# A change to a kernel

A Trainium2 kernel in Tile. Each change is traced through the code before it is run; then its result is given, and at the end why.

## The inputs

From the reference program:

~~~python
D_MODEL = 2048
BATCH = 1
SEQ = 256
DEPTH = 2
CHUNK = 64
N_META = 16
Q_BLOCK = 128
N_MIXERS = 2
RMS_EPS = 1e-6
DA_HEADS = 8
DA_HEAD_DIM = D_MODEL // (2 * DA_HEADS)
DA_V_DIM = 2 * DA_HEAD_DIM
ROPE_THETA = 500000.0
ROPE_DIM = DA_HEAD_DIM // 4
POOL_WINDOWS = (2, 4, 8, 16)
POOL_GROUPS = len(POOL_WINDOWS)
POOL_GROUP_DIM = D_MODEL // POOL_GROUPS
N_ATTN_LAYERS = (DEPTH + 1) // 2
N_POOL_LAYERS = DEPTH // 2
kernel_name = "hybrid_diffattn_pool_streaming_trunk"
_drawn_inputs = setup_inputs
def setup_inputs(seed: int = 0) -> dict:
    key = jax.random.key(seed)
    ks = jax.random.split(key, 16)
    D = D_MODEL
    f = jnp.float32
    nrm = jax.random.normal
    return {
        "x": nrm(ks[0], (BATCH, SEQ, D), f),
        "meta_tokens": nrm(ks[1], (N_META, D), f),
        "pre_norm_g": 1.0 + 0.05 * nrm(ks[2], (DEPTH, D), f),
        "post_norm_g": 1.0 + 0.05 * nrm(ks[3], (DEPTH, D), f),
        "attn_w_in": nrm(ks[4], (N_ATTN_LAYERS, D, 4 * D), f) * D ** -0.5,
        "attn_w_out": nrm(ks[5], (N_ATTN_LAYERS, D, D), f) * D ** -0.5,
        "attn_lambda_q1": 0.1 * nrm(ks[6], (N_ATTN_LAYERS, DA_HEAD_DIM), f),
        "attn_lambda_k1": 0.1 * nrm(ks[7], (N_ATTN_LAYERS, DA_HEAD_DIM), f),
        "attn_lambda_q2": 0.1 * nrm(ks[8], (N_ATTN_LAYERS, DA_HEAD_DIM), f),
        "attn_lambda_k2": 0.1 * nrm(ks[9], (N_ATTN_LAYERS, DA_HEAD_DIM), f),
        "attn_subln_g": 1.0 + 0.05 * nrm(ks[10], (N_ATTN_LAYERS, DA_V_DIM), f),
        "pool_w_in": nrm(ks[11], (N_POOL_LAYERS, D, 2 * D), f) * D ** -0.5,
        "pool_w_group": nrm(ks[12], (N_POOL_LAYERS, POOL_GROUPS, POOL_GROUP_DIM, POOL_GROUP_DIM), f) * POOL_GROUP_DIM ** -0.5,
        "pool_scale": 1.0 + 0.1 * nrm(ks[13], (N_POOL_LAYERS, D), f),
        "pool_w_out": nrm(ks[14], (N_POOL_LAYERS, D, D), f) * D ** -0.5,
    }
def setup_inputs(seed=0):
    import zlib
    import numpy as np
    out = dict(_drawn_inputs(seed))
    spreads = {}
    factors = {}
    for name, (base, spread) in spreads.items():
        noise = np.random.default_rng([zlib.crc32(name.encode()), seed]).standard_normal(out[name].shape)
        drawn = base * np.exp(spread * noise) if base else spread * noise
        out[name] = __import__('jax').numpy.asarray(drawn.astype(out[name].dtype))
    for name, factor in factors.items():
        out[name] = (out[name] * factor).astype(out[name].dtype)
    return out
~~~

## The kernel

This version passes the check below.

~~~python
import math
from contextlib import ExitStack
import numpy as np
import concourse.bass as bass
import concourse.tile as tile
from concourse import mybir
from concourse._compat import with_exitstack
F32 = mybir.dt.float32
F32R = mybir.dt.float32r
AF = mybir.ActivationFunctionType
ALU = mybir.AluOpType
AX = mybir.AxisListType
P = 128
D = 2048
KT = D // P
SEQ = 256
NMETA = 16
L = SEQ + NMETA
CHUNK = 64
NH = 8
DH = 128
ROPE = 32
THETA = 500000.0
EPS = 1e-6
WINDOWS = (2, 4, 8, 16)
LAM_INIT = 0.8 - 0.6 * math.exp(-0.3 * 0)
SCALE = DH ** -0.5
MASKED = -3.0e38
CW = 2048
TOK = ((0, 16), (16, 144), (144, 272))
WIN = (0, 16, 144)
C_PRE0, C_PRE1, C_POST0, C_SCALE, C_SUB, C_LAM, C_END = 0, 16, 32, 48, 64, 66, 70
@with_exitstack
def trunk(ctx: ExitStack, tc: tile.TileContext, hT, small, gpost1, rope, w_in, w_out, p_in, p_grp, p_out, out):
    nc = tc.nc
    dve, act, pool, pe = nc.vector, nc.scalar, nc.gpsimd, nc.tensor
    const = ctx.enter_context(tc.tile_pool(name="const", bufs=1))
    wpool = ctx.enter_context(tc.tile_pool(name="wpool", bufs=3))
    base = ctx.enter_context(tc.tile_pool(name="base", bufs=1))
    psum = ctx.enter_context(tc.tile_pool(name="psum", bufs=8, space=bass.MemoryType.PSUM))
    def bank(name):
        return psum.tile([P, 512], F32, tag="bank", name=name)
    chunks = []
    for h in range(NH):
        for t in (2 * h, 2 * h + 1, 16 + 2 * h, 17 + 2 * h, 32 + 2 * h, 33 + 2 * h):
            chunks.append(w_in[t])
    chunks += [w_in[48 + t] for t in range(KT)]
    chunks += [w_out[t] for t in range(KT)]
    order1 = []
    for t in range(KT):
        order1.append(("u", t))
        if t in (7, 10, 14):
            order1.append(("m", (7, 10, 14).index(t)))
    order1 += [("g", 0), ("m", 3)] + [("g", t) for t in range(1, KT)]
    for kind, t in order1:
        chunks.append(p_in[t] if kind == "u" else p_in[16 + t] if kind == "g" else p_grp[t])
    chunks += [p_out[t] for t in range(KT)]
    NCH = len(chunks)
    raw, halves = {}, {}
    def load(i, parts=1):
        if i >= NCH or i in raw:
            return
        t = wpool.tile([P, CW], F32, tag="raw", name=f"raw{i}", bufs=2)
        w = CW // parts
        for q in range(parts):
            nc.sync.dma_start(t[:, q * w:(q + 1) * w], chunks[i][:, q * w:(q + 1) * w])
        raw[i] = t
    def split(i, parts=1, lo=None, dst=None):
        if i >= NCH or i in halves:
            return
        load(i, parts)
        if dst is None:
            hi = wpool.tile([P, CW], F32R, tag="hi", name=f"hi{i}")
            lw = wpool.tile([P, CW], F32R, tag="lo", name=f"lo{i}")
        else:
            hi, lw = dst
        w = CW // parts
        for q in range(parts):
            s = slice(q * w, (q + 1) * w)
            act.copy(hi[:, s], raw[i][:, s])
            (lo or dve).tensor_tensor(out=lw[:, s], in0=raw[i][:, s], in1=hi.bitcast(F32)[:, s], op=ALU.subtract)
        halves[i] = (hi, lw)
    cur = [0]
    def fold(f, o):
        n = KT * L // 2
        while n >= L:
            dve.tensor_tensor(out=o if n == L else f[:, 0:n], in0=f[:, 0:n], in1=f[:, n:2 * n], op=ALU.add)
            n //= 2
    def take(ahead=True):
        i = cur[0]
        cur[0] += 1
        split(i)
        if ahead:
            split(i + 1)
            load(i + 2)
        return halves[i]
    def mm3(o, wh, wl, xh, xl, first, last):
        pe.matmul(o, wh, xh, start=first, stop=False)
        pe.matmul(o, wh, xl, start=False, stop=False)
        pe.matmul(o, wl, xh, start=False, stop=last)
    def busy(n):
        ps = bank("busy")
        for _ in range(n):
            pe.matmul(ps[:, 0:P], ones, ones, start=True, stop=True)
    sp = const.tile([P, C_END], F32, name="sp")
    nc.sync.dma_start(sp, small)
    rp = const.tile([P, 2, L], F32, name="rp")
    ident = const.tile([P, P], F32, name="ident")
    pool.memset(ident, 0.0)
    pool.affine_select(out=ident, in_=ident, pattern=[[-1, P]], compare_op=ALU.not_equal, fill=1.0,
                       base=0, channel_multiplier=1)
    ones = const.tile([P, P], F32, name="ones")
    pool.memset(ones, 1.0)
    warm = const.tile([P, 1], F32, name="warm")
    act.square(warm, ones[:, 0:1])
    ones_r = const.tile([P, P], F32R, name="ones_r")
    pool.tensor_copy(ones_r, ones)
    mhalf = const.tile([P, 3], F32, name="mhalf")
    pool.memset(mhalf, -0.5)
    rcol0 = const.tile([P, 3], F32, name="rcol0")
    lamc = const.tile([P, 1], F32, name="lamc")
    class Norm:
        def __init__(self, sq, name, r=None, more=None):
            self.pb = bank(f"rms_{name}")
            v = self.mean(sq, name, EPS)
            if more is not None:
                v = self.mean(more, name + "b", v)
            self.r = r if r is not None else const.tile([P, 3], F32, tag="nr", name=f"r_{name}")
            pool.tensor_tensor(out=self.r, in0=v, in1=mhalf, op=ALU.pow)
        def mean(self, sq, name, plus):
            c = 505 if isinstance(plus, float) else 508
            for j in range(3):
                self.last = pe.matmul(self.pb[:, c + j:c + j + 1], sq[:, WIN[j]:WIN[j] + P], ones[:, 0:1], start=True, stop=True)
            v = const.tile([P, 3], F32, tag="nv", name=f"v_{name}", bufs=2)
            if isinstance(plus, float):
                dve.tensor_scalar(out=v, in0=self.pb[:, c:c + 3], scalar1=1.0 / D, scalar2=plus, op0=ALU.mult, op1=ALU.add)
            else:
                dve.scalar_tensor_tensor(out=v, in0=self.pb[:, c:c + 3], scalar=1.0 / D, in1=plus, op0=ALU.mult, op1=ALU.add)
            return v
        def spread(self):
            for j, (a, b) in enumerate(TOK):
                pe.matmul(self.pb[:, a:b], self.r[:, j:j + 1].broadcast_to([P, P]), ident[:, 0:b - a], start=True, stop=True)
            return self.pb[:, 0:L]
    r0 = const.tile([P, L], F32, name="r0")
    xh = base.tile([P, KT, L], F32R, tag="xh", name="xh")
    xl = base.tile([P, KT, L], F32R, tag="xl", name="xl")
    oh = base.tile([P, KT, L], F32R, tag="oh", name="oh")
    ol = base.tile([P, KT, L], F32R, tag="ol", name="ol")
    on = base.tile([P, KT, L], F32, tag="big", name="on")
    busy(9)
    x0 = ExitStack()
    xp = x0.enter_context(tc.tile_pool(name="xp", bufs=1))
    xr = xp.tile([P, KT, L], F32, name="xr")
    raw01 = xp.tile([P, 2, CW], F32, name="raw01")
    sq0 = const.tile([P, L], F32, tag="sq", name="sq0")
    XC = (1, 1, 2, 4, 4, 2, 2)
    w01 = w_in.rearrange("c p f -> p c f")
    raw2 = wpool.tile([P, CW], F32, tag="raw", name="raw2", bufs=2)
    raw[0], raw[1], raw[2] = raw01[:, 0, :], raw01[:, 1, :], raw2
    a = 0
    for g, n in enumerate(XC):
        nc.sync.dma_start(xr[:, a:a + n, :], hT[:, a:a + n, :])
        nc.sync.dma_start(raw01[:, :, a * P:(a + n) * P], w01[:, 0:2, a * P:(a + n) * P])
        a += n
        if 2 <= g < 6:
            q = slice((g - 2) * 512, (g - 1) * 512)
            nc.sync.dma_start(raw2[:, q], chunks[2][:, q])
    load(3, 2)
    nc.sync.dma_start(rp, rope)
    for i in range(3):
        halves[i] = (wpool.tile([P, CW], F32R, tag="hi", name=f"hi{i}"), wpool.tile([P, CW], F32R, tag="lo", name=f"lo{i}"))
    acc0 = [bank(f"pq{i}") for i in range(5)]
    def split_part(i, s, lo):
        hi, lw = halves[i]
        act.copy(hi[:, s], raw[i][:, s])
        lo.tensor_tensor(out=lw[:, s], in0=raw[i][:, s], in1=hi.bitcast(F32)[:, s], op=ALU.subtract)
    def run_part(i, a, n):
        for k in range(a, a + n):
            mm3(acc0[i][:, 0:L], halves[i][0][:, k * P:(k + 1) * P], halves[i][1][:, k * P:(k + 1) * P],
                xh[:, k, :], xl[:, k, :], k == 0, k == KT - 1)
    a = 0
    for gi, n in enumerate(XC):
        s = slice(a * P, (a + n) * P)
        for k in range(a, a + n):
            g = sp[:, C_PRE0 + k:C_PRE0 + k + 1]
            t = act.activation(xh[:, k, :], xr[:, k, :], AF.Copy, scale=g)
            dve.scalar_tensor_tensor(out=xl[:, k, :], in0=xr[:, k, :], scalar=g, in1=xh.bitcast(F32)[:, k, :],
                                     op0=ALU.mult, op1=ALU.subtract)
            if k == a:
                split_part(0, s, dve)
                split_part(1, s, pool if gi else dve)
        for i in range(2):
            run_part(i, a, n)
        if gi >= 3:
            split_part(2, slice((gi - 3) * 512, (gi - 2) * 512), dve)
            run_part(2, 4 * (gi - 3), 4)
        a += n
    with tc.issue_after(t.ins):
        split(3, 4)
    xf = xr.rearrange("p k t -> p (k t)")
    for q in range(4):
        s = slice(4 * q * L, 4 * (q + 1) * L)
        with tc.issue_after(t.ins):
            act.square(xf[:, s], xf[:, s])
    run_part(3, 0, KT)
    split(4)
    fold(xf, sq0)
    load(5)
    load(6)
    split(5)
    run_part(4, 0, KT // 2)
    norm0 = Norm(sq0, "pre0", rcol0)
    run_part(4, KT // 2, KT // 2)
    split(6, lo=pool)
    dve.tensor_copy(r0, norm0.spread())
    dve.tensor_tensor(out=rp[:, 0, :], in0=rp[:, 0, :], in1=r0, op=ALU.mult)
    dve.tensor_tensor(out=rp[0:ROPE, 1, :], in0=rp[0:ROPE, 1, :], in1=r0[0:ROPE, :], op=ALU.mult)
    x0.close()
    l0 = ExitStack()
    att = l0.enter_context(tc.tile_pool(name="att", bufs=1))
    ssb = att.tile([P, NH, L], F32, name="ssb")
    lp = const.tile([P, 2], F32, name="lp")
    dve.tensor_tensor(out=lp, in0=sp[:, C_LAM:C_LAM + 2], in1=sp[:, C_LAM + 2:C_LAM + 4], op=ALU.mult)
    psl = bank("psl")
    pe.matmul(psl[:, 0:2], ones, lp, start=True, stop=True)
    le = const.tile([P, 2], F32, name="le")
    act.activation(le, psl[:, 0:2], AF.Exp)
    dve.scalar_tensor_tensor(out=lamc, in0=le[:, 0:1], scalar=LAM_INIT, in1=le[:, 1:2], op0=ALU.add, op1=ALU.subtract)
    sub = const.tile([P, 2], F32, name="sub")
    dve.tensor_scalar(out=sub, in0=sp[:, C_SUB:C_SUB + 2], scalar1=1.0 - LAM_INIT, scalar2=None, op0=ALU.mult)
    def proj(ps, n0, n1, rh, rl):
        wh, wl = take()
        for k in range(KT):
            mm3(ps[:, 0:n1 - n0], wh[:, k * P:(k + 1) * P], wl[:, k * P:(k + 1) * P],
                rh[:, k, n0:n1], rl[:, k, n0:n1], k == 0, k == KT - 1)
    SWAP = [(i + ROPE // 2) % ROPE for i in range(ROPE)]
    class Head:
        pass
    def qk_evac(hd, i, ps):
        dve.tensor_tensor(out=hd.qk[:, i, :], in0=ps[:, 0:L], in1=rp[:, 0, :], op=ALU.mult)
        dve.stream_shuffle(hd.sw[:, i, :], ps[0:ROPE, 0:L], SWAP)
    def qk_split(hd, s):
        dve.tensor_tensor(out=hd.sw[:, s, :], in0=hd.sw[:, s, :],
                          in1=rp[0:ROPE, 1:2, :].broadcast_to([ROPE, 2, L]), op=ALU.mult)
        dve.tensor_tensor(out=hd.qk[0:ROPE, s, :], in0=hd.qk[0:ROPE, s, :], in1=hd.sw[:, s, :], op=ALU.add)
        act.copy(hd.qkh[:, s, :], hd.qk[:, s, :])
        dve.tensor_tensor(out=hd.qkl[:, s, :], in0=hd.qk[:, s, :], in1=hd.qkh.bitcast(F32)[:, s, :], op=ALU.subtract)
    def v_evac(hd, j, ps):
        act.copy(hd.vT[:, j, :], ps[:, 0:L])
    vA = att.tile([96, 256], F32R, name="vA")
    tA = att.tile([96, L], F32R, name="tA")
    pool.memset(vA.bitcast(F32), 0.0)
    pool.memset(tA.bitcast(F32), 0.0)
    def v_turn(hd):
        pA, pB = bank(f"vA{hd.h}"), bank(f"vB{hd.h}")
        for j in range(2):
            pe.transpose(pB[:, j * P:(j + 1) * P], hd.vT[:, j, 16:144], ident)
            pe.transpose(pB[:, 256 + j * P:256 + (j + 1) * P], hd.vT[:, j, 144:272], ident)
            pe.transpose(pA[:, j * P:(j + 1) * P], hd.vT[:, j, 0:P], ident)
        hd.vh = att.tile([P, 2, 256], F32R, name=f"vh{hd.h}", tag="vh")
        hd.vl = att.tile([P, 2, 256], F32R, name=f"vl{hd.h}", tag="vl")
        for j in range(2):
            r = rcol0[:, j + 1:j + 2]
            act.activation(hd.vh[:, j, :], pB[:, 256 * j:256 * j + 256], AF.Copy, scale=r)
            dve.scalar_tensor_tensor(out=hd.vl[:, j, :], in0=pB[:, 256 * j:256 * j + 256], scalar=r,
                                     in1=hd.vh.bitcast(F32)[:, j, :], op0=ALU.mult, op1=ALU.subtract)
        r = rcol0[0:NMETA, 0:1]
        for o in (0, 32):
            act.activation(vA[o:o + NMETA, :], pA[0:NMETA, 0:256], AF.Copy, scale=r)
        dve.scalar_tensor_tensor(out=vA[64:64 + NMETA, :], in0=pA[0:NMETA, 0:256], scalar=r,
                                 in1=vA.bitcast(F32)[0:NMETA, :], op0=ALU.mult, op1=ALU.subtract)
    def scores(hd):
        h = hd.h
        hd.a = []
        for b, (q0, q1) in enumerate(TOK):
            nk, nq = q1, q1 - q0
            if b == 0:
                ps = bank(f"s{h}_0")
                pe.matmul(ps[:, 0:64], hd.qm.rearrange("p m t k -> p (m t k)"),
                          hd.qs[:, :, 2:4, 0:NMETA].rearrange("p t m k -> p m t k"), start=True, stop=True)
                s0 = att.tile([NMETA, 2, NMETA], F32, name=f"s0_{h}", tag="s0")
                for m in range(2):
                    c, r = 32 * m, 64 * m
                    dve.tensor_copy(s0[:, m, :], ps[r:r + NMETA, c:c + NMETA])
                    dve.tensor_tensor(out=s0[:, m, :], in0=s0[:, m, :], in1=ps[r:r + NMETA, c + NMETA:c + 2 * NMETA], op=ALU.add)
                    dve.tensor_tensor(out=s0[:, m, :], in0=s0[:, m, :], in1=ps[r + 32:r + 32 + NMETA, c:c + NMETA], op=ALU.add)
                S = [s0[:, m, :] for m in range(2)]
            else:
                pss = [bank(f"s{h}_{b}_{m}") for m in range(2)] if b == 2 else [bank(f"s{h}_{b}")] * 2
                off = [0, 0 if b == 2 else 256]
                S = []
                for m in range(2):
                    o = pss[m][:, off[m]:off[m] + nk]
                    qs, ks = slice(q0, q0 + P), slice(0, nk)
                    pe.matmul(o, hd.qkh[:, m, qs], hd.qkh[:, 2 + m, ks], start=True, stop=False)
                    pe.matmul(o, hd.qkh[:, m, qs], hd.qkl[:, 2 + m, ks], start=False, stop=False)
                    pe.matmul(o, hd.qkl[:, m, qs], hd.qkh[:, 2 + m, ks], start=False, stop=True)
                    S.append(o)
            mx = att.tile([P, 2], F32, name=f"mx{h}_{b}", tag=f"mx{b}")
            if b == 0:
                dve.reduce_max(mx[0:nq, :], s0, axis=AX.X)
            elif b == 2:
                for m in range(2):
                    dve.memset(pss[m][0:CHUNK, nk - CHUNK:nk], MASKED)
                    dve.reduce_max(mx[:, m:m + 1], S[m], axis=AX.X)
            else:
                two = pss[0].rearrange("p (m k) -> p m k", m=2)
                dve.memset(two[0:CHUNK, :, nk - CHUNK:nk], MASKED)
                dve.reduce_max(mx[0:nq, :], two[0:nq, :, 0:nk], axis=AX.X)
            dve.tensor_scalar(out=mx[0:nq, :], in0=mx[0:nq, :], scalar1=-SCALE, scalar2=None, op0=ALU.mult)
            e = att.tile([P, 2, nk], F32, name=f"e{h}_{b}", tag=f"e{b}")
            z = att.tile([P, 2], F32, name=f"z{h}_{b}", tag=f"z{b}")
            for m in range(2):
                act.activation(e[0:nq, m, :], S[m], AF.Exp, bias=mx[0:nq, m:m + 1], scale=SCALE, accum_out=z[0:nq, m:m + 1])
            dve.reciprocal(z[0:nq, :], z[0:nq, :])
            dve.tensor_tensor(out=z[0:nq, 1:2], in0=z[0:nq, 1:2], in1=lamc[0:nq, :], op=ALU.mult)
            act.activation(e[0:nq, 1, :], e[0:nq, 1, :], AF.Copy, scale=z[0:nq, 1:2])
            A = att.tile([P, max(nk, P)], F32, name=f"a{h}_{b}", tag=f"a{b}")
            dve.scalar_tensor_tensor(out=A[0:nq, 0:nk], in0=e[0:nq, 0, :], scalar=z[0:nq, 0:1], in1=e[0:nq, 1, :],
                                     op0=ALU.mult, op1=ALU.subtract)
            hd.a.append(A)
    def a_turn(hd):
        h = hd.h
        pA, pB = bank(f"aA{h}"), bank(f"aB{h}")
        pe.transpose(pB[:, 256:384], hd.a[2][:, 144:272], ident)
        pe.transpose(pB[:, 0:128], hd.a[1][:, 16:144], ident)
        pe.transpose(pB[:, 128:256], hd.a[2][:, 16:144], ident)
        pe.transpose(pA[0:NMETA, 0:16], hd.a[0][0:NMETA, 0:NMETA], ident[0:NMETA, 0:NMETA])
        pe.transpose(pA[:, 16:144], hd.a[1][:, 0:P], ident)
        pe.transpose(pA[:, 144:272], hd.a[2][:, 0:P], ident)
        hd.th = att.tile([P, 384], F32R, name=f"th{h}", tag="th")
        hd.tl = att.tile([P, 384], F32R, name=f"tl{h}", tag="tl")
        act.copy(hd.th, pB[:, 0:384])
        dve.tensor_tensor(out=hd.tl, in0=pB[:, 0:384], in1=hd.th.bitcast(F32), op=ALU.subtract)
        for o in (0, 64):
            act.copy(tA[o:o + NMETA, :], pA[0:NMETA, 0:L])
        dve.tensor_tensor(out=tA[32:32 + NMETA, :], in0=pA[0:NMETA, 0:L], in1=tA.bitcast(F32)[0:NMETA, :], op=ALU.subtract)
    def values(hd):
        h = hd.h
        hd.sq = att.tile([P, 2, L], F32, name=f"sq{h}", tag="e2")
        for j in range(2):
            s = slice(j * P, (j + 1) * P)
            po = bank(f"o{h}_{j}")
            pe.matmul(po[:, 0:L], vA[:, s], tA, start=True, stop=False)
            mm3(po[:, 16:272], hd.vh[:, 0, s], hd.vl[:, 0, s], hd.th[:, 0:256], hd.tl[:, 0:256], False, False)
            mm3(po[:, 144:272], hd.vh[:, 1, s], hd.vl[:, 1, s], hd.th[:, 256:384], hd.tl[:, 256:384], False, True)
            act.square(hd.sq[:, j, :], po[:, 0:L])
            act.activation(on[:, 2 * h + j, :], po[:, 0:L], AF.Copy, scale=sub[:, j:j + 1])
        dve.tensor_tensor(out=hd.sq[:, 0, :], in0=hd.sq[:, 0, :], in1=hd.sq[:, 1, :], op=ALU.add)
        hd.sh = att.tile([P, 2, L], F32R, name=f"sh{h}", tag="sh")
        act.copy(hd.sh[:, 0, :], hd.sq[:, 0, :])
        dve.tensor_tensor(out=hd.sh[:, 1, :], in0=hd.sq[:, 0, :], in1=hd.sh.bitcast(F32)[:, 0, :], op=ALU.subtract)
    def sums(hd):
        ps = bank(f"sn{hd.h}")
        pe.matmul(ps[:, 0:L], ones_r, hd.sh[:, 0, :], start=True, stop=False)
        pe.matmul(ps[:, 0:L], ones_r, hd.sh[:, 1, :], start=False, stop=True)
        dve.tensor_scalar(out=ssb[:, hd.h, :], in0=ps[:, 0:L], scalar1=1.0 / (2 * DH), scalar2=EPS, op0=ALU.mult, op1=ALU.add)
    def silu_gate(g):
        hd = heads[g // 2]
        ps = bank(f"pg{g}")
        proj(ps, 0, L, xh, xl)
        gs = att.tile([P, L], F32, name=f"gs{g}", tag="gs", bufs=2)
        dve.tensor_tensor(out=gs, in0=ps[:, 0:L], in1=r0, op=ALU.mult)
        act.activation(gs, gs, AF.Silu)
        return gs
    def gate(g, gs):
        dve.tensor_tensor(out=on[:, g, :], in0=on[:, g, :], in1=ssb[:, g // 2, :], op=ALU.mult)
        dve.tensor_tensor(out=on[:, g, :], in0=on[:, g, :], in1=gs, op=ALU.mult)
        act.copy(oh[:, g, :], on[:, g, :])
        dve.tensor_tensor(out=ol[:, g, :], in0=on[:, g, :], in1=oh.bitcast(F32)[:, g, :], op=ALU.subtract)
    heads = [Head() for _ in range(NH)]
    cur[0] = 5
    split(7, lo=pool)
    gates = {}
    for slot in range(NH * 6 + KT):
        if slot < NH * 6:
            h, i = divmod(slot, 6)
            hd = heads[h]
            if i == 0:
                hd.h = h
                hd.qk = att.tile([P, 4, L], F32, name=f"qk{h}", tag="qk")
                hd.qs = att.tile([P, 2, 4, L], F32R, name=f"qs{h}", tag="qs")
                hd.qkh, hd.qkl = hd.qs[:, 0], hd.qs[:, 1]
                hd.qm = att.tile([P, 2, 2, 32], F32R, name=f"qm{h}", tag="qm")
                hd.sw = att.tile([ROPE, 4, L], F32, name=f"sw{h}", tag="sw")
                hd.vT = att.tile([P, 2, L], F32, name=f"vT{h}", tag="vT")
            if slot < 5:
                ps = acc0[slot]
            else:
                ps = bank(f"pq{slot}")
                proj(ps, 0, L, xh, xl)
            if slot == 7:
                scores(heads[0])
                v_turn(heads[0])
            if i < 4:
                qk_evac(hd, i, ps)
                if i % 2:
                    qk_split(hd, slice(i - 1, i + 1))
                if i == 1:
                    pool.tensor_copy(hd.qm, hd.qs[:, :, 0:2, 0:32].rearrange("p t m k -> p m t k"))
            else:
                v_evac(hd, i - 4, ps)
        else:
            g = slot - NH * 6
            gates[g] = silu_gate(g)
        ph, pi = divmod(slot - 6, 6)
        if ph == 0:
            pi = pi - 1 if pi > 1 else -1
        if 0 <= ph < NH:
            hd = heads[ph]
            if pi == 0:
                scores(hd)
                v_turn(hd)
            elif pi == 2:
                a_turn(hd)
            elif pi == 3:
                values(hd)
            elif pi == 4:
                sums(hd)
                if ph >= NH - 2:
                    s = ssb[:, 0:NH - 1, :] if ph == NH - 2 else ssb[:, NH - 1:NH, :]
                    act.activation(s.rearrange("p h t -> p (h t)"), s.rearrange("p h t -> p (h t)"), AF.Sqrt)
        q = slot - (NH * 6 - 1)
        if 0 <= q < NH:
            dve.reciprocal(ssb[:, q, :], ssb[:, q, :])
        if slot >= NH * 6:
            gate(slot - NH * 6, gates.pop(slot - NH * 6))
    l0.close()
    yg = base.tile([P, KT, L], F32, tag="big", name="yg")
    l1 = ctx.enter_context(tc.tile_pool(name="l1", bufs=1))
    h1 = l1.tile([P, KT, L], F32, tag="h1", name="h1")
    for q in range(4):
        nc.sync.dma_start(h1[:, 4 * q:4 * q + 4, :], hT[:, 4 * q:4 * q + 4, :])
    gp1 = l1.tile([P, D], F32, name="gp1")
    nc.sync.dma_start(gp1, gpost1.broadcast_to([P, D]))
    sqy = const.tile([P, L], F32, tag="sq", name="sqy")
    sqz = const.tile([P, L], F32, name="sqz")
    NS = 3
    IU = cur[0] + KT
    for m in range(KT):
        ps = bank(f"py{m}")
        proj(ps, 0, L, oh, ol)
        t = sqy if m == 0 else sqz if m == KT - 1 else l1.tile([P, L], F32, tag="tmp", name=f"sqy{m}", bufs=2)
        act.square(t, ps[:, 0:L])
        if 0 < m < KT - 1:
            pool.tensor_tensor(out=sqy, in0=sqy, in1=t, op=ALU.add)
        act.activation(yg[:, m, :], ps[:, 0:L], AF.Copy, scale=sp[:, C_POST0 + m:C_POST0 + m + 1])
        if m >= KT - 5:
            if m == KT - 5:
                ht = l1.tile([P, 2, CW], F32R, tag="ht", name="w_spare")
                split(IU, dst=(ht[:, 0, :], ht[:, 1, :]))
            elif m >= KT - 3:
                split(IU + m - KT + 3)
                load(IU + m - KT + 4)
                load(IU + m - KT + 5)
    hh = base.tile([P, KT, L], F32R, tag="xh", name="hh")
    hl = base.tile([P, KT, L], F32R, tag="xl", name="hl")
    r1 = l1.tile([P, L], F32, name="r1")
    def un0(t):
        return NMETA - WINDOWS[t // 4]
    i0 = cur[0]
    cur[0] += NS
    load(i0 + NS)
    load(i0 + NS + 1)
    norm = Norm(sqy, "post0", more=sqz)
    with tc.issue_after(norm.last.ins):
        busy(5)
    pr = norm.spread()
    busy(9)
    act.copy(r0, pr)
    accu = [bank(f"pu{t}") for t in range(NS)]
    for k in range(KT):
        if k < 2:
            dve.tensor_tensor(out=yg[:, k, :], in0=yg[:, k, :], in1=pr, op=ALU.mult)
        else:
            pool.tensor_tensor(out=yg[:, k, :], in0=yg[:, k, :], in1=r0, op=ALU.mult)
        dve.tensor_tensor(out=h1[:, k, :], in0=h1[:, k, :], in1=yg[:, k, :], op=ALU.add)
        g = sp[:, C_PRE1 + k:C_PRE1 + k + 1]
        t = act.activation(hh[:, k, :], h1[:, k, :], AF.Copy, scale=g)
        if k == 4:
            gate3 = t
        dve.scalar_tensor_tensor(out=hl[:, k, :], in0=h1[:, k, :], scalar=g, in1=hh.bitcast(F32)[:, k, :],
                                 op0=ALU.mult, op1=ALU.subtract)
        for t in range(NS):
            w, n0 = halves[i0 + t], un0(t)
            mm3(accu[t][:, 0:L - n0], w[0][:, k * P:(k + 1) * P], w[1][:, k * P:(k + 1) * P],
                hh[:, k, n0:L], hl[:, k, n0:L], k == 0, k == KT - 1)
    with tc.issue_after(gate3.ins):
        split(i0 + NS)
    sq1 = const.tile([P, L], F32, tag="sq", name="sq1")
    yf, hf = yg.rearrange("p k t -> p (k t)"), h1.rearrange("p k t -> p (k t)")
    for q in range(4):
        s = slice(4 * q * L, 4 * (q + 1) * L)
        act.square(yf[:, s], hf[:, s])
    fold(yf, sq1)
    ht = l1.tile([P, 2, D], F32, tag="ht", name="ht")
    def turn_h(q):
        for b in range(2):
            ps = bank(f"ht{q}_{b}")
            for j in range(4):
                pe.transpose(ps[:, j * P:(j + 1) * P], h1[:, 4 * q + j, TOK[b + 1][0]:TOK[b + 1][1]], ident)
            act.copy(ht[:, b, 4 * q * P:(4 * q + 4) * P], ps)
    mx = base.tile([P, KT, SEQ], F32, tag="big", name="mx")
    zh = base.tile([P, KT, SEQ], F32R, tag="oh", name="zh")
    zl = base.tile([P, KT, SEQ], F32R, tag="ol", name="zl")
    def pooled(t, ps):
        w, n0 = WINDOWS[t // 4], un0(t)
        n = L - n0
        u = l1.tile([P, L], F32, tag="u", name=f"u{t}", bufs=2)
        dve.tensor_tensor(out=u[:, 0:n], in0=ps[:, 0:n], in1=r1[:, n0:L], op=ALU.mult)
        s, step, m = u, 1, n
        while step < w:
            s2 = l1.tile([P, L], F32, tag=f"s{step % 3}", name=f"s{t}_{step}")
            dve.tensor_tensor(out=s2[:, 0:m - step], in0=s[:, step:m], in1=s[:, 0:m - step], op=ALU.add)
            s, m, step = s2, m - step, step * 2
        df = l1.tile([P, SEQ], F32, tag="df", name=f"df{t}")
        dve.scalar_tensor_tensor(out=df, in0=s[:, m - SEQ:m], scalar=1.0 / w, in1=u[:, n - SEQ:n], op0=ALU.mult, op1=ALU.subtract)
        act.copy(zh[:, t, :], df)
        dve.tensor_tensor(out=zl[:, t, :], in0=df, in1=zh.bitcast(F32)[:, t, :], op=ALU.subtract)
    def mixing(gi):
        wh, wl = take()
        for j in range(4):
            ps = bank(f"pm{gi}_{j}")
            for k in range(4):
                c = k * 512 + j * P
                mm3(ps[:, 0:SEQ], wh[:, c:c + P], wl[:, c:c + P], zh[:, 4 * gi + k, :], zl[:, 4 * gi + k, :], k == 0, k == 3)
            m = 4 * gi + j
            act.activation(mx[:, m, :], ps[:, 0:SEQ], AF.Copy, scale=sp[:, C_SCALE + m:C_SCALE + m + 1])
    def gate1(t, ps):
        gs = l1.tile([P, L], F32, tag="u", name=f"gs1_{t}", bufs=2)
        dve.tensor_tensor(out=gs[:, 0:SEQ], in0=ps[:, 0:SEQ], in1=r1[:, NMETA:L], op=ALU.mult)
        act.activation(gs[:, 0:SEQ], gs[:, 0:SEQ], AF.Silu)
        dve.tensor_tensor(out=mx[:, t, :], in0=mx[:, t, :], in1=gs[:, 0:SEQ], op=ALU.mult)
        act.copy(zh[:, t, :], mx[:, t, :])
        dve.tensor_tensor(out=zl[:, t, :], in0=mx[:, t, :], in1=zh.bitcast(F32)[:, t, :], op=ALU.subtract)
    i0 = NCH - 4
    late = []
    for kind, t in order1:
        if kind == "u":
            if t >= NS:
                accu.append(bank(f"pu{t}"))
                proj(accu[t], un0(t), L, hh, hl)
                if t == NS:
                    norm1 = Norm(sq1, "pre1")
                elif t == NS + 1:
                    act.copy(r1, norm1.spread())
                    for i in range(t):
                        pooled(i, accu[i])
                if t > NS:
                    pooled(t, accu[t])
            if t in (5, 7, 9, 10):
                turn_h((5, 7, 9, 10).index(t))
        elif kind == "m":
            mixing(t)
        else:
            ps = bank(f"pv{t}")
            proj(ps, NMETA, L, hh, hl)
            if t == 8:
                rawx = l1.tile([P, 2, CW], F32, tag="h1", name="rawx")
                for q in range(2):
                    raw[i0 + q] = rawx[:, q, :]
                    nc.sync.dma_start(raw[i0 + q], chunks[i0 + q])
            if t == 0:
                late.append((t, ps))
            else:
                for a_ in late:
                    gate1(*a_)
                late = []
                gate1(t, ps)
    y = base.tile([P, 2, D], F32, tag="big", name="y")
    part_s = const.tile([P, 2, 5], F32, name="part_s")
    rf = const.tile([P, 2], F32, name="rf")
    def out_mm(ps, b, kq, wh, wl, c0=0, cn=512):
        for j in range(4):
            k = 4 * kq + j
            c = slice(512 * j + c0, 512 * j + c0 + cn)
            s = slice(b * P, b * P + P)
            pe.matmul(ps, zh[:, k, s], wh[:, c], start=k == 0, stop=False)
            pe.matmul(ps, zh[:, k, s], wl[:, c], start=False, stop=False)
            pe.matmul(ps, zl[:, k, s], wh[:, c], start=False, stop=k == KT - 1)
    def out_evac(ps, b, i, c0, cn):
        junk = l1.tile([P, 512], mybir.dt.bfloat16, name=f"junk{b}_{i}", tag="junk")
        act.activation(junk[:, 0:cn], ps[:, 0:cn], AF.Square, accum_out=part_s[:, b, i:i + 1])
        dve.tensor_tensor(out=y[:, b, c0:c0 + cn], in0=ps[:, 0:cn], in1=gp1[:, c0:c0 + cn], op=ALU.mult)
    def out_store(b):
        r = rf[:, b:b + 1]
        dve.reduce_sum(r, part_s[:, b, :], axis=AX.X)
        dve.tensor_scalar(out=r, in0=r, scalar1=1.0 / D, scalar2=EPS, op0=ALU.mult, op1=ALU.add)
        pool.tensor_tensor(out=r, in0=r, in1=mhalf[:, 0:1], op=ALU.pow)
        for n in range(4):
            c = slice(n * 512, (n + 1) * 512)
            if b and n == 3:
                act.activation(y[:, b, c], y[:, b, c], AF.Copy, scale=r)
                pool.tensor_tensor(out=ht[:, b, c], in0=ht[:, b, c], in1=y[:, b, c], op=ALU.add)
            else:
                dve.scalar_tensor_tensor(out=ht[:, b, c], in0=y[:, b, c], scalar=r, in1=ht[:, b, c],
                                         op0=ALU.mult, op1=ALU.add)
            nc.sync.dma_start(out[b * P:(b + 1) * P, c], ht[:, b, c])
    eh = base.tile([P, 2, CW], F32R, tag="xh", name="eh")
    el = base.tile([P, 2, CW], F32R, tag="xl", name="el")
    for n in range(3):
        pst = [bank(f"pz{n}_{b}") for b in range(2)]
        for kq in range(4):
            w = take()
            for b in range(2):
                out_mm(pst[b], b, kq, *w)
            if kq == 1 and n < 2:
                q = n
                split(i0 + q, dst=(eh[:, q, :], el[:, q, :]))
        for b in range(2):
            out_evac(pst[b], b, n, 512 * n, 512)
    for q in range(2, 4):
        split(i0 + q)
    for b in range(2):
        for c in range(2):
            ps = bank(f"pz3_{b}_{c}")
            for kq in range(4):
                out_mm(ps[:, 0:256], b, kq, *halves[i0 + kq], 256 * c, 256)
            out_evac(ps, b, 3 + c, 1536 + 256 * c, 256)
        out_store(b)
def _tiles(w):
    n = w.shape[1] // P
    return np.ascontiguousarray(w.reshape(KT, P, n, P).transpose(2, 1, 0, 3)).reshape(n, P, CW)
def _cols(v):
    return np.ascontiguousarray(np.asarray(v).reshape(-1, P).T)
def _rope_consts():
    pos = np.arange(L, dtype=np.float32)
    inv = np.float32(THETA) ** (-np.arange(0, ROPE, 2, dtype=np.float32) / np.float32(ROPE))
    ang = (pos[:, None] * inv[None, :].astype(np.float32)).astype(np.float32)
    c, s = np.cos(ang).T.astype(np.float32), np.sin(ang).T.astype(np.float32)
    r = np.zeros((P, 2, L), np.float32)
    r[:, 0] = 1.0
    r[0:ROPE, 0] = np.concatenate([c, c])
    r[0:ROPE, 1] = np.concatenate([-s, s])
    return r
def kernel(x, meta_tokens, pre_norm_g, post_norm_g, attn_w_in, attn_w_out, attn_lambda_q1, attn_lambda_k1,
           attn_lambda_q2, attn_lambda_k2, attn_subln_g, pool_w_in, pool_w_group, pool_scale, pool_w_out):
    import concourse.bacc as bacc
    from concourse.bass_utils import run_bass_kernel_spmd
    A = np.asarray
    h = np.concatenate([A(meta_tokens), A(x)[0]], axis=0)
    arrays = {
        "hT": np.ascontiguousarray(h.T.reshape(KT, P, L).transpose(1, 0, 2)),
        "small": np.ascontiguousarray(np.concatenate([
            _cols(A(pre_norm_g)[0]), _cols(A(pre_norm_g)[1]), _cols(A(post_norm_g)[0]), _cols(A(pool_scale)[0]),
            _cols(A(attn_subln_g)[0]), _cols(A(attn_lambda_q1)[0]), _cols(A(attn_lambda_q2)[0]),
            _cols(A(attn_lambda_k1)[0]), _cols(A(attn_lambda_k2)[0])], axis=1)),
        "gpost1": np.ascontiguousarray(A(post_norm_g)[1:2]),
        "rope": _rope_consts(),
        "w_in": _tiles(A(attn_w_in)[0]),
        "w_out": _tiles(A(attn_w_out)[0]),
        "p_in": _tiles(A(pool_w_in)[0]),
        "p_grp": np.ascontiguousarray(A(pool_w_group)[0].reshape(4, 4, P, 512).transpose(0, 2, 1, 3)).reshape(4, P, CW),
        "p_out": np.ascontiguousarray(
            A(pool_w_out)[0].reshape(4, 4, P, 4, 512).transpose(3, 0, 2, 1, 4)).reshape(16, P, CW),
    }
    nc = bacc.Bacc("TRN2", target_bir_lowering=False, num_devices=1)
    args = [nc.dram_tensor(f"in_{n}", a.shape, mybir.dt.from_np(a.dtype), kind="ExternalInput").ap()
            for n, a in arrays.items()]
    args.append(nc.dram_tensor("out_0", (SEQ, D), F32, kind="ExternalOutput").ap())
    with tile.TileContext(nc) as tc:
        trunk(tc, *args)
    r = run_bass_kernel_spmd(nc, [{f"in_{n}": a for n, a in arrays.items()}], core_ids=[0])
    return r.results[0]["out_0"].reshape(1, SEQ, D)
~~~

## The check

Each version is built for the chip and then run in the instruction-level simulator with its race detector on. The run must end, and the outputs must be finite and agree with the reference within bounds. A version can fail by a data race, a semaphore race, a deadlock, NaN or inf, wrong values, a read of memory that it has not written, or a refusal by the build. The simulator fills memory that was never written with NaN and refuses most reads of bytes that still belong to an earlier tile. Tile gives a tile its slot at its first write; tiles of one tag take their slots in the order in which the code first writes them, while other ready work may be reordered; a deadlock over slots is found when the kernel is built.

## Change 1, to the kernel above

~~~diff
--- before.py
+++ after.py
@@ -65,7 +65,7 @@
         for q in range(parts):
             nc.sync.dma_start(t[:, q * w:(q + 1) * w], chunks[i][:, q * w:(q + 1) * w])
         raw[i] = t
-    def split(i, parts=1, lo=None, dst=None):
+    def split(i, parts=1, dst=None):
         if i >= NCH or i in halves:
             return
         load(i, parts)
@@ -78,7 +78,7 @@
         for q in range(parts):
             s = slice(q * w, (q + 1) * w)
             act.copy(hi[:, s], raw[i][:, s])
-            (lo or dve).tensor_tensor(out=lw[:, s], in0=raw[i][:, s], in1=hi.bitcast(F32)[:, s], op=ALU.subtract)
+            dve.tensor_tensor(out=lw[:, s], in0=raw[i][:, s], in1=hi.bitcast(F32)[:, s], op=ALU.subtract)
         halves[i] = (hi, lw)
     cur = [0]
     def fold(f, o):
@@ -170,10 +170,10 @@
     for i in range(3):
         halves[i] = (wpool.tile([P, CW], F32R, tag="hi", name=f"hi{i}"), wpool.tile([P, CW], F32R, tag="lo", name=f"lo{i}"))
     acc0 = [bank(f"pq{i}") for i in range(5)]
-    def split_part(i, s, lo):
+    def split_part(i, s):
         hi, lw = halves[i]
         act.copy(hi[:, s], raw[i][:, s])
-        lo.tensor_tensor(out=lw[:, s], in0=raw[i][:, s], in1=hi.bitcast(F32)[:, s], op=ALU.subtract)
+        dve.tensor_tensor(out=lw[:, s], in0=raw[i][:, s], in1=hi.bitcast(F32)[:, s], op=ALU.subtract)
     def run_part(i, a, n):
         for k in range(a, a + n):
             mm3(acc0[i][:, 0:L], halves[i][0][:, k * P:(k + 1) * P], halves[i][1][:, k * P:(k + 1) * P],
@@ -187,12 +187,12 @@
             dve.scalar_tensor_tensor(out=xl[:, k, :], in0=xr[:, k, :], scalar=g, in1=xh.bitcast(F32)[:, k, :],
                                      op0=ALU.mult, op1=ALU.subtract)
             if k == a:
-                split_part(0, s, dve)
-                split_part(1, s, pool if gi else dve)
+                split_part(0, s)
+                split_part(1, s)
         for i in range(2):
             run_part(i, a, n)
         if gi >= 3:
-            split_part(2, slice((gi - 3) * 512, (gi - 2) * 512), dve)
+            split_part(2, slice((gi - 3) * 512, (gi - 2) * 512))
             run_part(2, 4 * (gi - 3), 4)
         a += n
     with tc.issue_after(t.ins):
@@ -211,7 +211,7 @@
     run_part(4, 0, KT // 2)
     norm0 = Norm(sq0, "pre0", rcol0)
     run_part(4, KT // 2, KT // 2)
-    split(6, lo=pool)
+    split(6)
     dve.tensor_copy(r0, norm0.spread())
     dve.tensor_tensor(out=rp[:, 0, :], in0=rp[:, 0, :], in1=r0, op=ALU.mult)
     dve.tensor_tensor(out=rp[0:ROPE, 1, :], in0=rp[0:ROPE, 1, :], in1=r0[0:ROPE, :], op=ALU.mult)
@@ -370,7 +370,6 @@
         dve.tensor_tensor(out=ol[:, g, :], in0=on[:, g, :], in1=oh.bitcast(F32)[:, g, :], op=ALU.subtract)
     heads = [Head() for _ in range(NH)]
     cur[0] = 5
-    split(7, lo=pool)
     gates = {}
     for slot in range(NH * 6 + KT):
         if slot < NH * 6:
@@ -397,7 +396,7 @@
                 if i % 2:
                     qk_split(hd, slice(i - 1, i + 1))
                 if i == 1:
-                    pool.tensor_copy(hd.qm, hd.qs[:, :, 0:2, 0:32].rearrange("p t m k -> p m t k"))
+                    act.copy(hd.qm, hd.qs[:, :, 0:2, 0:32].rearrange("p t m k -> p m t k"))
             else:
                 v_evac(hd, i - 4, ps)
         else:
@@ -415,7 +414,7 @@
                 a_turn(hd)
             elif pi == 3:
                 values(hd)
-            elif pi == 4:
+            elif pi == 4 + (ph == NH - 1):
                 sums(hd)
                 if ph >= NH - 2:
                     s = ssb[:, 0:NH - 1, :] if ph == NH - 2 else ssb[:, NH - 1:NH, :]
@@ -443,7 +442,7 @@
         t = sqy if m == 0 else sqz if m == KT - 1 else l1.tile([P, L], F32, tag="tmp", name=f"sqy{m}", bufs=2)
         act.square(t, ps[:, 0:L])
         if 0 < m < KT - 1:
-            pool.tensor_tensor(out=sqy, in0=sqy, in1=t, op=ALU.add)
+            dve.tensor_tensor(out=sqy, in0=sqy, in1=t, op=ALU.add)
         act.activation(yg[:, m, :], ps[:, 0:L], AF.Copy, scale=sp[:, C_POST0 + m:C_POST0 + m + 1])
         if m >= KT - 5:
             if m == KT - 5:
@@ -467,26 +466,33 @@
         busy(5)
     pr = norm.spread()
     busy(9)
-    act.copy(r0, pr)
-    accu = [bank(f"pu{t}") for t in range(NS)]
-    for k in range(KT):
-        if k < 2:
-            dve.tensor_tensor(out=yg[:, k, :], in0=yg[:, k, :], in1=pr, op=ALU.mult)
-        else:
-            pool.tensor_tensor(out=yg[:, k, :], in0=yg[:, k, :], in1=r0, op=ALU.mult)
-        dve.tensor_tensor(out=h1[:, k, :], in0=h1[:, k, :], in1=yg[:, k, :], op=ALU.add)
-        g = sp[:, C_PRE1 + k:C_PRE1 + k + 1]
-        t = act.activation(hh[:, k, :], h1[:, k, :], AF.Copy, scale=g)
-        if k == 4:
-            gate3 = t
-        dve.scalar_tensor_tensor(out=hl[:, k, :], in0=h1[:, k, :], scalar=g, in1=hh.bitcast(F32)[:, k, :],
-                                 op0=ALU.mult, op1=ALU.subtract)
-        for t in range(NS):
-            w, n0 = halves[i0 + t], un0(t)
-            mm3(accu[t][:, 0:L - n0], w[0][:, k * P:(k + 1) * P], w[1][:, k * P:(k + 1) * P],
-                hh[:, k, n0:L], hl[:, k, n0:L], k == 0, k == KT - 1)
-    with tc.issue_after(gate3.ins):
-        split(i0 + NS)
+    accu = [bank(f"pu{t}") for t in range(NS + 1)]
+    def u_part(t, k):
+        w, n0 = halves[i0 + t], un0(t)
+        mm3(accu[t][:, 0:L - n0], w[0][:, k * P:(k + 1) * P], w[1][:, k * P:(k + 1) * P],
+            hh[:, k, n0:L], hl[:, k, n0:L], k == 0, k == KT - 1)
+    halves[i0 + NS] = (wpool.tile([P, CW], F32R, tag="hi", name="hi_u"), wpool.tile([P, CW], F32R, tag="lo", name="lo_u"))
+    k = 0
+    for n in (1, 1, 2, 2, 2, 2, 2, 2, 2):
+        ks = slice(k, k + n)
+        dve.tensor_tensor(out=yg[:, ks, :], in0=yg[:, ks, :], in1=pr.unsqueeze(1).broadcast_to([P, n, L]), op=ALU.mult)
+        dve.tensor_tensor(out=h1[:, ks, :], in0=h1[:, ks, :], in1=yg[:, ks, :], op=ALU.add)
+        for j in range(k, k + n):
+            g = sp[:, C_PRE1 + j:C_PRE1 + j + 1]
+            t = act.activation(hh[:, j, :], h1[:, j, :], AF.Copy, scale=g)
+            dve.scalar_tensor_tensor(out=hl[:, j, :], in0=h1[:, j, :], scalar=g, in1=hh.bitcast(F32)[:, j, :],
+                                     op0=ALU.mult, op1=ALU.subtract)
+        for j in range(k, k + n):
+            for u in range(NS):
+                u_part(u, j)
+        k += n
+        if k in (4, 6, 8, 10):
+            with tc.issue_after(t.ins):
+                split_part(i0 + NS, slice((k - 4) * 256, (k - 2) * 256))
+        if k in (6, 8, 10, 12):
+            for j in range(2 * k - 12, 2 * k - 8):
+                u_part(NS, j)
+    cur[0] += 1
     sq1 = const.tile([P, L], F32, tag="sq", name="sq1")
     yf, hf = yg.rearrange("p k t -> p (k t)"), h1.rearrange("p k t -> p (k t)")
     for q in range(4):
@@ -538,9 +544,12 @@
     for kind, t in order1:
         if kind == "u":
             if t >= NS:
-                accu.append(bank(f"pu{t}"))
-                proj(accu[t], un0(t), L, hh, hl)
+                if t > NS:
+                    accu.append(bank(f"pu{t}"))
+                    proj(accu[t], un0(t), L, hh, hl)
                 if t == NS:
+                    split(cur[0])
+                    load(cur[0] + 1)
                     norm1 = Norm(sq1, "pre1")
                 elif t == NS + 1:
                     act.copy(r1, norm1.spread())
@@ -581,20 +590,18 @@
     def out_evac(ps, b, i, c0, cn):
         junk = l1.tile([P, 512], mybir.dt.bfloat16, name=f"junk{b}_{i}", tag="junk")
         act.activation(junk[:, 0:cn], ps[:, 0:cn], AF.Square, accum_out=part_s[:, b, i:i + 1])
-        dve.tensor_tensor(out=y[:, b, c0:c0 + cn], in0=ps[:, 0:cn], in1=gp1[:, c0:c0 + cn], op=ALU.mult)
-    def out_store(b):
+        def scaled():
+            dve.tensor_tensor(out=y[:, b, c0:c0 + cn], in0=ps[:, 0:cn], in1=gp1[:, c0:c0 + cn], op=ALU.mult)
+        return scaled
+    def out_store(b, y_last):
         r = rf[:, b:b + 1]
         dve.reduce_sum(r, part_s[:, b, :], axis=AX.X)
         dve.tensor_scalar(out=r, in0=r, scalar1=1.0 / D, scalar2=EPS, op0=ALU.mult, op1=ALU.add)
         pool.tensor_tensor(out=r, in0=r, in1=mhalf[:, 0:1], op=ALU.pow)
-        for n in range(4):
-            c = slice(n * 512, (n + 1) * 512)
-            if b and n == 3:
-                act.activation(y[:, b, c], y[:, b, c], AF.Copy, scale=r)
-                pool.tensor_tensor(out=ht[:, b, c], in0=ht[:, b, c], in1=y[:, b, c], op=ALU.add)
-            else:
-                dve.scalar_tensor_tensor(out=ht[:, b, c], in0=y[:, b, c], scalar=r, in1=ht[:, b, c],
-                                         op0=ALU.mult, op1=ALU.add)
+        y_last()
+        for c in (slice(0, 256), slice(256, 768), slice(768, 1280), slice(1280, D)):
+            dve.scalar_tensor_tensor(out=ht[:, b, c], in0=y[:, b, c], scalar=r, in1=ht[:, b, c],
+                                     op0=ALU.mult, op1=ALU.add)
             nc.sync.dma_start(out[b * P:(b + 1) * P, c], ht[:, b, c])
     eh = base.tile([P, 2, CW], F32R, tag="xh", name="eh")
     el = base.tile([P, 2, CW], F32R, tag="xl", name="el")
@@ -608,7 +615,7 @@
                 q = n
                 split(i0 + q, dst=(eh[:, q, :], el[:, q, :]))
         for b in range(2):
-            out_evac(pst[b], b, n, 512 * n, 512)
+            out_evac(pst[b], b, n, 512 * n, 512)()
     for q in range(2, 4):
         split(i0 + q)
     for b in range(2):
@@ -616,8 +623,10 @@
             ps = bank(f"pz3_{b}_{c}")
             for kq in range(4):
                 out_mm(ps[:, 0:256], b, kq, *halves[i0 + kq], 256 * c, 256)
-            out_evac(ps, b, 3 + c, 1536 + 256 * c, 256)
-        out_store(b)
+            scaled = out_evac(ps, b, 3 + c, 1536 + 256 * c, 256)
+            if c == 0:
+                scaled()
+        out_store(b, scaled)
 def _tiles(w):
     n = w.shape[1] // P
     return np.ascontiguousarray(w.reshape(KT, P, n, P).transpose(2, 1, 0, 3)).reshape(n, P, CW)
~~~

### Trace

1. Hunks in order.
   - `split` and `split_part` lose `lo`; every low half is now subtracted on `dve`. Tags `hi`, `lo` and `raw` are involved.
   - `split(7, lo=pool)` is removed.
   - The `hd.qm` copy moves from `pool` to `act`.
   - `sums` for head 7 moves from `pi == 4` to `pi == 5`.
   - The `sqy` add moves from `pool` to `dve`.
   - The layer-1 loop is regrouped as `(1, 1, 2, 2, 2, 2, 2, 2, 2)`. It takes a fourth accumulator bank, `hi_u`/`lo_u` tiles, piecewise splits, and `u_part(NS, j)` matmuls. `act.copy(r0, pr)` goes.
   - At `t == NS` the `proj` is gone; `split(cur[0])` and `load(cur[0] + 1)` appear.
   - `out_evac` returns a closure, `out_store` takes `y_last`, and the store slices change.

2. Is any low half left on an illegal engine? All are SBUF to SBUF with F32 views of `hi`, and `dve` already did the same form in `split(3, 4)`. Both inputs start at partition 0, so the quadrant warning about two SBUF inputs is not met.

3. Does chunk 7 still get its halves? `cur[0] = 5`. Slot 5 runs `take()`: i=5, `split(6)` is already present, `load(7)`. Slot 6: i=6, `split(7)`, `load(8)`. Slot 7 then takes 7. The `hi` order stays 5, 6, 7, 8, so `split(i + 1)` covers the removed line.

4. The `qm` copy on `act` reads `hd.qs[:, :, 0:2, 0:32]`, which `qk_split` wrote at i=1 for both halves. The destination is F32R in SBUF, and its shape is unchanged. ScalarE may write SBUF. Nothing remains open.

5. Head 7 sums: ph=7 spans slots 48 to 53, so `pi == 5` is slot 53. `values` ran at slot 51, so `hd.sh` is written. The Sqrt on `ssb[:, 7:8]` follows at slot 53, and the reciprocal for q=7 is at slot 54. The first gate that reads `ssb[:, 7]` is g=14, slot 62. For heads 0 to 6 the expression is still 4; head 6 is at slot 46, before q=0 at slot 47. The order holds.

6. The `sqy` sum on `dve`: `sqy` is written by `act.square` at m=0, then added for m=1..14, while m=15 goes to `sqz`. Writer and readers are tracked by tile, so the engine change adds no hole.

7. Chunk indices in layer 1. `i0 = cur[0]`, `cur[0] += 3`, and after the loop `cur[0] += 1`, giving i0+4. Chunks i0..i0+2 have halves from the w_out loop, and i0+3 and i0+4 are loaded as raw. At `t == NS`, `split(i0+4)` and `load(i0+5)`; at t=4 `take()` returns i0+4, which is u4 in `order1`. The weight bookkeeping agrees.

8. Slots of `hi`: IU-1, IU+1 and IU+2 hold the three, while IU sits in `w_spare`. `hi_u` is first written at k=4 and needs the IU-1 slot, which is free once py15 ends. The halves of i0+4 are written after the loop and need a slot released by the loop's `u_part` matmuls. No cycle appears.

9. Banks: `rms_post0`, `pu0` to `pu3`, plus two short-lived `busy` banks come to 7 of 8. Later, `rms_pre1` and `pu4` join four accumulators, making 6. Each accumulator has a bank of its own, so one group's `start` does not clear another's bits.

10. Operands of the grouped multiply: `yg[:, ks, :]` in SBUF and `pr.unsqueeze(1).broadcast_to([P, n, L])` in PSUM. That is one PSUM tensor input, which the Trainium skill's PSUM page allows on VectorE. The shape is [P, n, 272] on each side. `r0` has no reader left behind the place where `act.copy(r0, pr)` stood.

11. Loop by hand. `k += n` stands before both tests. Values of k after the increment: 1, 2, 4, 6, 8, 10, 12, 14, 16. After value k, `hh` and `hl` hold rows 0..k-1.
    - `split_part` slices `(k - 4) * 256 : (k - 2) * 256`: k=4 gives 0:512, k=6 gives 512:1024, k=8 gives 1024:1536, k=10 gives 1536:2048. In weight tiles of 128 columns these are j 0..3, 4..7, 8..11 and 12..15.
    - All four have been written before their matmuls at k=6, 8, 10 and 12, so the weight side is sound.

12. Are the activations there as well? The lines are `for j in range(2 * k - 12, 2 * k - 8): u_part(NS, j)`, and `u_part` reads `hh[:, k, n0:L], hl[:, k, n0:L]` with its parameter equal to j.
    - k=6: j=0..3, rows 0..5 written. Fine.
    - k=8: j=4..7, rows 0..7 written. Fine, just.
    - k=10: j=8, 9, 10, 11, rows 0..9 written. Rows 10 and 11 are not.
    - k=12: j=12..15, rows 0..11 written. None of the four is there.
    The weight split advances four tiles per group while the activation rows advance two, so the fourth accumulator overtakes them.

13. Could some line write rows 10 and 11 earlier? The only writes of `hh` are `act.activation(hh[:, j, :], ...)` inside this loop, with j=10, 11 in the next group (k 10 to 12). `hh` is `base.tile(... tag="xh", name="hh")`, a new tile in the slot of `xh`, and `hl` likewise in that of `xl`. The bytes at rows 10 and 11 were last written as layer-0 `xh`/`xl`. Tile records dependencies in the order the code traces, so the later write becomes a write-after-read behind the matmul, never a producer for it. The write must wait for the matmul, hence no schedule rescues the read.

14. Is it a race instead? The later write is ordered after the read by that tracked dependency, so nothing is unordered. The read touches bytes of the new tile's slot that still belong to the earlier tile, which the simulator refuses before the values could be compared.

15. The tail, briefly. `scaled()` runs at once for c=0, and for c=1 as `y_last()` after the `pow`. It writes y columns 1792:2048 before the store slices 0:256, 256:768, 768:1280 and 1280:2048, which cover everything. All five `part_s` columns of a `b` are written before its `reduce_sum`. `norm1` reads `sq1` after `fold`. This closes.

16. Weighing: one certain fault stands, u_part(3, 10) at k=10 reading `hh[:, 10, 0+un0:L]` ahead of its first write, on every schedule. Wrong values would only be its consequence if the read were let through. The forecast is a refused read of another tile's leftover data.

Verdict before the run: it reads memory that it has not written, or goes out of bounds (chance of passing: 3 in 100).

### Result

The version read memory that it had not written, or went out of bounds.

~~~text
RuntimeError: Attempt to read data for sbuf tensor hh_6038 (id: 506) accessed memory that's potentially conflicting with
  - xh_86 (line 145, id: 16)
~~~

## Trying a fix

Steps 12 to 14 found it: hh_6038 (id 506) is the tile whose rows 10 and 11 u_part(3, j) reads at k=10, and xh_86 (line 145, id 16) is the earlier tile in that slot. A repair must keep j below k and behind its weight piece.

~~~diff
--- before.py
+++ after.py
@@ -490,6 +490,6 @@
             with tc.issue_after(t.ins):
                 split_part(i0 + NS, slice((k - 4) * 256, (k - 2) * 256))
-        if k in (6, 8, 10, 12):
-            for j in range(2 * k - 12, 2 * k - 8):
+        if k in (4, 8, 12, 16):
+            for j in range(k - 4, k):
                 u_part(NS, j)
     cur[0] += 1
~~~

At k=4, 8, 12 and 16 the ranges cover j 0..15 once, in order, and read only rows below k. Their weight pieces are written at k=4, 6, 8 and 10, in the code before the matmuls. The first piece now has no group of lag, which is only a tracked wait. Slots and the count of 7 banks stay as they were. A fault hidden in the later tail remains the main risk. Chance of passing: 91 in 100.

The patched version passed the check.

The run confirms that all sixteen `u_part(NS, j)` calls now follow the rows they read; the patched version was not run on a chip. The patch cures the fault and keeps the fourth accumulator in the loop. It gives up the group of lag between the first weight piece and its matmuls, and tiles 8 to 15 come at k=12 and 16. No other `u_part` call needs mending. No run tested the other hunks alone.

## Why change 1 failed

By the message and the check, most reads of bytes that still belong to an earlier tile are refused, this matmul's read of `hh` among them. Tile records dependencies in the order in which the code traces the instructions, so a write that the code places after the read never becomes its producer. Before the change, `proj(accu[t], un0(t), L, hh, hl)` for `t == NS` stood after the loop, so all sixteen rows had been written.

A chip would be harmed (not run): the code writes these rows only after the matmuls, so six of sixteen K tiles of `pu3` would multiply stale layer-0 activations.

The trace in hindsight. The cause is the one reached. Step 12 decided it by setting `range(2 * k - 12, 2 * k - 8)` against the rows finished at each k, and step 13 named the earlier tile in that slot. The result settles the choice in step 14 between a race and a refused read. The patched version keeps everything else in the change and passes, so nothing else in the change fails the check in the simulator. That does not settle the change for a chip.

To carry over. When a matmul accumulation is interleaved with the loop that produces its operands, tabulate for every trigger the highest index read against the count written, separately for the weights and for the activations.
